# A change to a kernel

A Trainium2 kernel in raw Bass. Each change is traced through the code before it is run; then its result is given, and at the end why.

## The inputs

From the reference program:

~~~python
D_MODEL = 1024
BATCH = 1
SEQ = 1024
DEPTH = 1
DEC_BATCH = 8
DEC_SEQ = 4
PAST_LEN = 2048
PAGE_SIZE = 128
NORM_EPS = 1e-6
SSD_D_INNER = D_MODEL
SSD_HEAD_DIM = 64
SSD_N_HEADS = SSD_D_INNER // SSD_HEAD_DIM
SSD_N_GROUPS = 4
SSD_D_STATE = 128
SSD_CONV = 4
SSD_CHUNK = 128
SSD_CONV_DIM = SSD_D_INNER + 2 * SSD_N_GROUPS * SSD_D_STATE
ATT_WINDOWS = (128, 512, 2048)
ATT_DILATIONS = (1, 4, 16)
ATT_N_GROUPS = 3
ATT_HEADS = 8
ATT_HEAD_DIM = 64
ATT_WIDTH = ATT_HEADS * ATT_HEAD_DIM
ROPE_DIM = ATT_HEAD_DIM // 4
ROPE_THETA = 500000.0
MEM_LEN = 256
MEM_HEADS = 4
MEM_HEAD_DIM = 128
MEM_WIDTH = MEM_HEADS * MEM_HEAD_DIM
N_BRANCHES = 3
IN_SIZES = (SSD_D_INNER, SSD_CONV_DIM, SSD_N_HEADS, ATT_N_GROUPS * 3 * ATT_WIDTH, ATT_WIDTH, MEM_WIDTH, MEM_WIDTH, N_BRANCHES * D_MODEL)
D_IN_PROJ = sum(IN_SIZES)
NEG_INF = -1e30
kernel_name = 'hybrid_ssd_dilated_attn_decoder_step'
~~~

The reference program's inputs, by name, type and shape:

~~~text
x_prompt: float32 [1, 1024, 1024]
x_sample: float32 [8, 4, 1024]
mem_prompt: float32 [1, 256, 1024]
cache_win128_kv: float32 [8, 128, 2, 8, 64]
cache_win512_kv: float32 [8, 512, 2, 8, 64]
cache_win2048_kv: float32 [8, 2048, 2, 8, 64]
cache_mem_kv: float32 [8, 256, 2, 4, 128]
state_conv: float32 [8, 3, 2048]
state_ssm: float32 [8, 16, 64, 128]
norm_in_w: float32 [1024]
w_in: float32 [1024, 12304]
conv_w: float32 [4, 2048]
conv_b: float32 [2048]
dt_bias: float32 [16]
a_log: float32 [16]
d_skip: float32 [16]
ssd_norm_w: float32 [1024]
mem_norm_w: float32 [1024]
w_mem_kv: float32 [1024, 1024]
w_br_ssd: float32 [1024, 1024]
w_br_att: float32 [512, 1024]
w_br_mem: float32 [512, 1024]
w_out: float32 [1024, 1024]
norm_f_w: float32 [1024]
~~~

## The kernel

This version passes the check below. Parts that the changes do not touch are left out, as marked.

~~~python
from contextlib import ExitStack
import numpy as np
import concourse.bass as bass
from concourse import mybir
F32 = mybir.dt.float32
F32R = mybir.dt.float32r
ALU = mybir.AluOpType
ACT = mybir.ActivationFunctionType
AX = mybir.AxisListType.X
P = 128
D = 1024
KT8 = D // P
SEQ = 1024
NB = SEQ // P
BS, TS = 8, 4
NS = BS * TS
TOK = SEQ + NS
MEM = 256
HEADS, HD = 8, 64
AW = HEADS * HD
MH, MD = 4, 128
GROUPS = ((128, 1), (512, 4), (2048, 16))
NG = len(GROUPS)
SH, SP, SG, SN = 16, 64, 4, 128
CONV = 4
CD = D + 2 * SG * SN
C_Z, C_XBC, C_DT = 0, D, D + CD
C_QKV = C_DT + SH
C_ZATT = C_QKV + NG * 3 * AW
C_QMEM = C_ZATT + AW
C_ZMEM = C_QMEM + MH * MD
C_GATE = C_ZMEM + MH * MD
EPS = 1e-6
CW = 256
THIRD = TOK // 3
OROW = AW + 2 * HEADS
HROW = OROW // 2
HH = HEADS // 2
NFT = 48
FT_XBC, FT_GATE, FT_QMEM, FT_ZMEM = 0, 16, 40, 44
# ... lines 41 to 85 left out
CONST, CONST_AT = constants()
NCONST = CONST.shape[1]
NAMES = ['x_prompt', 'x_sample', 'mem_prompt', 'cache_win128_kv', 'cache_win512_kv', 'cache_win2048_kv',
         'cache_mem_kv', 'state_conv', 'state_ssm', 'norm_in_w', 'w_in', 'conv_w', 'conv_b', 'dt_bias', 'a_log',
         'd_skip', 'ssd_norm_w', 'mem_norm_w', 'w_mem_kv', 'w_br_ssd', 'w_br_att', 'w_br_mem', 'w_out', 'norm_f_w']
N_MEM_FILL, N_TAIL_FILL, N_SAMPLE_FILL = 8, 2, 9
PASSES = ((1, 4),)
PASS_AT = {1: 0}
def last_part(y):
    return 2 * y + 1 if y < BS // 2 else 4 * y - BS // 2 - 1
def plan():
    chunks, sched = [], []
    def chunk(kind, detail, src, col):
        chunks.append((kind, detail, src, col))
        return len(chunks) - 1
# ... lines 101 to 108 left out
    def project(n):
        kind = chunks[n][0]
        if kind in ("mk", "mv"):
# ... lines 112 to 120 left out
        return steps
    units = []
    def unit(*u):
        units.append(u)
        return len(units) - 1
    def beside(todo, fillers):
        steps = []
        for n in fillers:
            steps += [[s] for s in project(n) + [("split", n)]]
        return around(todo, steps)
    def heads_steps(qkv):
        steps, waiting = [], []
        for n in qkv:
            kind = chunks[n][0]
            for t in range(NB + 1):
                now = [waiting.pop(0)] if len(waiting) >= 3 or (kind == "v" and waiting) else []
                steps.append(now + [("tok", n, t)])
                if kind != "v" and t < NB:
                    waiting.append(("turn", n, t))
            steps.append([("split", n)])
        return steps
    def around(todo, steps):
        groups = []
        for i in range(len(todo) + 1):
            cur, old = todo[i:i + 1], todo[i - 1:i] if i else []
            groups.append([("scores", a) for a in cur] + [("ptrans", a) for a in old])
            groups.append([("softmax", a) for a in cur])
            groups.append([("pv", a) for a in old])
        return spread(groups, steps)
    def spread(groups, steps):
        out, done = [], 0
        for i, g in enumerate(groups):
            out += g
            upto = len(steps) * (i + 1) // len(groups)
            for step in steps[done:upto]:
                out += step
            done = upto
        return out
    k0, k1, v0, v1 = mem_chunks
    def row_step(i):
        return [("norm_v", i)] + [("norm_h", i - 1)] * (i >= 1) + [("norm_a", i + 1)] * (i < 10) + [("norm_l", i - 2)] * (i >= 2) + [("norm_x", i)]
    T, E, turn = (lambda n, t: ("tok", n, t)), (lambda n, t: ("mem_out", n, t)), (lambda n: ("turn", n, 0))
    L = lambda n: ("low", n)
    between = {2: [("load0", 0)], 3: [("split0", 0)], 4: [("low0", 0), ("load0", 1), T(k0, 0)], 5: [T(k0, 1), E(k0, 0), ("split0", 1)],
               6: [("low0", 1), E(k0, 1), T(k1, 0)], 7: [turn(k0), T(k1, 1), E(k1, 0)], 8: [E(k1, 1), ("turned", k0), ("split", k0)],
               9: [L(k0), ("dt_w",), T(v0, 0), turn(k1)],
               10: [("norm_h", 10), ("norm_l", 9), ("norm_l", 10), ("turned", k1), T(v0, 1), E(v0, 0), ("split", k1), L(k1), E(v0, 1)]}
    sched += [("norm_a", 0)]
    for i in range(11):
        sched += row_step(i) + between.get(i, [])
    sched += [T(v1, 0), T(v1, 1), E(v1, 0), ("split", v0), L(v0), ("dt",), E(v1, 1), ("split", v1), L(v1), ("dt_out",)]
    for n in qm + zm:
        sched += project(n) + [("split", n)]
        if n == qm[0]:
            sched.insert(len(sched) - 4, ("dt_rows",))
    fillers = []
    def take(k):
        got = []
        for _ in range(k):
            if fill_src:
                got.append(chunk(*fill_src.pop(0)))
        return got
    sched += beside([unit("mem", t) for t in range(NB)], take(N_MEM_FILL))
    todo = []
    for g in range(NG):
        for h in range(2):
            qkv = [chunk(k, (g, h), "w_in", C_QKV + g * 3 * AW + j * AW + CW * h) for j, k in enumerate("qkv")]
            if h == 0 and g in PASS_AT:
                sched.insert(len(sched) - 1, ("perm", PASS_AT[g]))
            sched += around(todo, heads_steps(qkv))
            todo = [unit("att", g, b, h) for b in range(NB)]
    sched += beside(todo, take(N_TAIL_FILL))
    sets = []
    for b in range(BS):
        for t in range(TS):
            sets += [("att", b, g, t) for g in (1, 2)]
    sets += [("att", b, 0, None) for b in range(BS)]
    sets += [("mem", b, k, None) for b in range(BS) for k in range(MEM // P)]
    values = []
    for b in range(BS):
        values += [("att", b, g, t) for t in range(TS) for g in (1, 2)] + [("att", b, 0, None)]
    values += [("mem", b, k, None) for b in range(BS) for k in range(MEM // P)]
    part_end = [9 * b + 8 for b in range(BS)] + [9 * BS + 2 * b + 1 for b in range(BS)]
    def gate_steps(k):
        steps = []
        for n in take(k):
            steps += [[s] for s in project(n) + [("split", n)]]
        return steps
    steps = gate_steps(N_SAMPLE_FILL)
# ... lines 210 to 214 left out
        side += [[("sprep", g)], []]
    group, weight = [], 0
    for n, x in enumerate(sets):
        group.append(("skey", n))
        weight += 1
        if weight >= 4:
            side.append(group)
            group, weight = [], 0
    side += [group + [("skey", len(sets))], [("ssoft", 0)], [], [], [("ssoft", 1)], [], [], [("ssoft", 2)], [], []]
    sval = []
    for n in range(len(values)):
        sval.append([("sval", n)])
        sval[-1] += [("sod", x) for x in range(2 * BS) if part_end[x] + 2 == n]
        sval[-1] += [("soT", y) for y in range(5) if part_end[last_part(y)] + 5 == n]
    side += [sum(sval[i:i + 8], []) for i in range(0, len(sval), 8)]
    sched += spread(side, steps)
    steps = gate_steps(1)
    for i, x in enumerate([[("sod", 15)], [("soT", 5)], [("sout", 2)], [], [("ssd_setup",)], [("tail",)], [("ssd_dA",)]]):
        sched += x + steps[i]
    core = []
    for c in range(NB):
        core.append([("ssd", c, 0)] + ([("ssd", c - 1, 5)] if c else []))
        core += [[("ssd", c, 1)], [("ssd", c, 2)]]
        core.append(([("ssd", c - 1, 6)] if c else []) + [("ssd", c, 3)])
        core.append([("ssd", c, 4)])
    core += [[("ssd", NB - 1, 5)], [("ssd", NB - 1, 6)], [("ssd_state",)], [("ssd", NB, 0)]]
    core += [[("ssd", NB, q)] for q in (1, 2, 3)]
    core += [[(q, b)] for b in range(BS) for q in ("ssd_sb", "ssd_sd", "ssd_so")]
    core += [[("ssd_st",)], [("ssd_sy",)]]
    core += [[("ssd", NB, q)] for q in (4, 5, 6)] + [[], []] + [[("yb", k)] for k in range(KT8)]
    n_gate, n_ya = 31, 4
    core[n_gate - 3] += [("yal", k) for k in range(3)]
    for i in range(n_ya):
        core[n_gate + i] += [("yal", k) for k in ((3, 4), (5, 6), (7,), ())[i]]
        core[n_gate + i] += [("ya", 2 * i), ("ya", 2 * i + 1)]
    sched += spread(core[:n_gate], gate_steps(len(fill_src)))
    for x in core[n_gate:n_gate + n_ya]:
        sched += x
    steps = []
    for i in range(4):
        n = chunk("p1", 2 * i, "att+mem", CW * i)
        for f in range(2):
            ft = 2 * i + f
            for br in range(2):
                for j in range(3):
                    steps.append([("p1", n, f, br, j)])
                    if j == 0 and (ft, br) != (0, 0) and ft + br < KT8:
                        steps[-1].append(("p1g", ft + br, 1 - br))
        steps.append([("split", n)])
    sched += spread(core[n_gate + n_ya:], steps)
    for i in range(4):
        n = chunk("p2", 2 * i, "w_br_ssd", CW * i)
        sched += [("p2", n, f, j) for f in range(2) for j in range(3)] + [("split", n)]
    for i in range(4):
        n = chunk("out", i, "w_out", CW * i)
        sched += [("out", n, t) for t in range(NB + 1)] + [("split", n)]
    for s in [s for s in sched if s[0] == "silu" and s[2] == 1]:
        i = sched.index(s)
        sched.insert(i + 3, sched.pop(i))
    for s in [s for s in sched if s[0] == "split" and ("low", s[1]) not in sched]:
        i = sched.index(s)
        later = [k for k in range(i + 1, min(i + 16, len(sched))) if sched[k][0] == "pv" or sched[k][0] == "ssd" and sched[k][2] == 3]
        at = (later[0] if later else i) + 1
        sched.insert(at + (sched[at][0] == "turn" if at < len(sched) else 0), ("low", s[1]))
    return chunks, sched, units, sets, values, part_end
def build_program(nc, io, outs):
    chunks, sched, units, sets, values, part_end = plan()
    n_chunks = len(chunks)
    order = {}
    kinds = {}
    for s in sched:
        order[s] = kinds.setdefault(s[0], 0)
        kinds[s[0]] += 1
    proj = {}
    for s in sched:
        if s[0] in ("tok", "feat", "p1", "p2", "out"):
            proj[s] = len(proj)
    n_act_proj = sum(s[0] in ("tok", "feat") for s in sched)
    slot_of, slot_stores, turned = {}, [], {}
    for s in sched:
        if s[0] != "tok":
            continue
        _, n, t = s
        kind, detail = chunks[n][0], chunks[n][1]
        if kind == "mv" or (kind == "v" and t < NB):
            continue
        slot_of[s] = len(slot_of)
        if kind == "mk" or kind in ("z", "za") or t == NB:
            stores = 1
        elif kind == "q":
            stores = 0
        else:
            g = detail[0]
            stores = ((t == NB - 1), (t % 2), 1)[g]
        slot_stores.append(int(stores))
    for s in sched:
        if s[0] == "turn":
            turned[s] = len(turned)
# ... lines 313 to 319 left out
    stored_before = [[0] * 4]
    for c, k in enumerate(slot_stores):
        row = list(stored_before[-1])
        row[c % 4] += k
# ... lines 324 to 333 left out
    o_use, o_count = {}, 0
    for a, u in enumerate(units):
        o_count += 1
        o_use[a] = o_count - 1
    n_mem = sum(u[0] == "mem" for u in units)
    first_att = {(g, h): n_mem + NB * (2 * g + h) for g in range(NG) for h in range(2)}
    assert all(units[first_att[g, h] + b] == ("att", g, b, h) for g, h in first_att for b in range(NB))
    def half_free(g, h):
        return n_mem if g == 0 else first_att[g - 1, h] + NB
# ... lines 343 to 351 left out
    def place_hi(u, k):
        return ((k - 1) % 6 if k < 6 else 13 - k) if u >= perm_at[0] else k
    def place_lo(u, k):
        return (k - 1) % KT8 if u >= perm_at[0] else k
    with ExitStack() as ctx:
        def sem(name):
            return ctx.enter_context(nc.semaphore(name))
        def sb(stack, name, shape, dt=F32):
            return stack.enter_context(nc.sbuf_tensor(name, shape, dt))
        def dram(name, shape):
            return nc.dram_tensor(name, shape, F32, kind="Internal").ap()
# ... lines 363 to 370 left out
        bank = [ctx.enter_context(nc.psum_tensor(f"bank{i}", [P, 512], F32)) for i in range(8)]
        con = sb(ctx, "con", [P, NCONST])
        def table(name):
            a, b = CONST_AT[name]
            return con[:, a:b]
# ... lines 376 to 439 left out
        QT = sb(area, "QT", [P, 4, SEQ])
        KTt = sb(area, "KT", [P, 4, SEQ])
        V = sb(area, "V", [P, NB, AW])
# ... lines 443 to 451 left out
        NRING = 6
# ... lines 453 to 561 left out
        def wsrc(n):
            _, _, src, col = chunks[n]
            if src == "att+mem":
                halves = [io["w_br_att"][:, col:col + CW], io["w_br_mem"][:, col:col + CW]]
            else:
                halves = [io[src][512 * i:512 * i + 512, col:col + CW] for i in range(2)]
            return [a.rearrange("(k p) n -> p k n", p=P) for a in halves]
        def token_cols(buf, k, g, b):
            if g == 2 and PASSES[PASS_AT.get(2, 0)][1] == 4:
                lo = 2 * P * (b % 4) + b // 4
                return buf[:, k, lo:lo + 2 * P - 1:2]
            return buf[:, k, P * b:P * b + P]
        def kv_rows(g, b, kv, c0, n):
            out = outs[2 + g].rearrange("a t s h d -> (a t) s (h d)")[:, kv, c0:c0 + n]
            if g == 0:
                return [(0, P, out)] if b == NB - 1 else []
            if g == 1:
                return [(0, P, out.rearrange("(i r) c -> r i c", r=4)[b // 2])] if b % 2 else []
            return [(0, P, out.rearrange("(i r) c -> r i c", r=8)[b])]
        def perm_pairs(buf, lo, hi, spare):
            steps = [(buf[:, a, :], buf[:, a + 1, :].bitcast(F32)) for a in range(lo, hi - 1)]
            return steps + [(buf[:, hi - 1, :], spare)]
        def perm_out(i, dst):
            old, new = PASSES[i]
            if old == 4 and new == 8:
                return dst[:, 0:SEQ].rearrange("p (e r n) -> p r e n", e=2, r=4)
            return dst[:, 0:SEQ].rearrange("p (r n) -> p r n", r=new if old == 1 else SEQ // old)
        def perm_in(i, src):
            old, new = PASSES[i]
            if old == 4 and new == 8:
                return src[:, 0:SEQ].rearrange("p (r n e) -> p r e n", e=2, r=4)
            return src[:, 0:SEQ].rearrange("p (n r) -> p r n", r=new if old == 1 else SEQ // old)
        def third_parts(u, j):
# ... lines 595 to 598 left out
            for r in range(4):
                a, b = max(lo, 256 * r), min(hi, 256 * r + 256)
                if a < b:
                    first = 4 * (a - 256 * r) + r
# ... lines 603 to 606 left out
        def feat_done_stores(k):
            return 16 * (k // 2)
        n_qz = 2 * MH
        def qz_stored(eng):
            for j in range(2):
                eng.wait_ge(s_fst[j], 16 * n_qz // 2)
        def kept(ft):
            return qmem[:, ft - FT_QMEM, :] if ft < FT_ZMEM else zmem[:, ft - FT_ZMEM, :]
        def norm_src(i):
            if i < 2:
                return io["mem_prompt"].rearrange("a (n p) d -> (a n) p d", p=P)[i], P
            if i < 10:
                return io["x_prompt"].rearrange("a (n p) d -> (a n) p d", p=P)[i - 2], P
            return io["x_sample"].rearrange("b t d -> (b t) d"), NS
        def norm_dst(i, hi, q):
            ks = slice(4 * q, 4 * q + 4)
            if i < 2:
                return (memTh if hi else memTl)[:, ks, P * i:P * i + P]
            n = P if i < 10 else NS
            return (hTh if hi else hTl)[:, ks, P * (i - 2):P * (i - 2) + n]
        def keys(a):
            u = units[a]
            if u[0] == "mem":
                return 2, None, 0
            _, g, b, _ = u
            if g == 2:
                return 1, "two", b
            if b == 0 or (g == 1 and b % 2 == 0):
                return 1, "diag", b
            return 2, "prev", b - 1
# ... lines 637 to 754 left out
        s_yal = sem("s_yal")
# ... lines 756 to 769 left out
        for n, (kind, b, g, t) in enumerate(sets):
# ... lines 771 to 777 left out
        def keys_evicted(eng, v):
            if on_act[v]:
                eng.wait_ge(s_skA, sum(on_act[:v + 1]))
            else:
                eng.wait_ge(s_skD, v + 1 - sum(on_act[:v + 1]))
        dt_cols = fraw_a[0:2 * SH, 3:3 + TOK]
        def fraw_of(c):
            return fraw_a if c % 2 == 0 else fraw_b
        def kv_loads(i):
            return 16 * len(range(i, 2 * len(sets), NRING))
        def v_hi(n):
            return v_high[:, n % 4, :]
        def v_lo(n):
            return v_low[:, n % 4, :] if n % 4 < 3 else v_last
        def part_bank(x):
            return bank[4 + x % 4]
        def turned_with(x):
            return x // 2 if x < BS else BS // 2 + (x - BS) // 4
        def prev_slot(b):
            return yst[:, :, :] if b % 2 else xflat[:, D:2 * D].rearrange("p (i n) -> p i n", i=8)
        def btb(b):
            return (Lflat if b % 2 == 0 else xflat)[0:NS, 512:1024]
        def sprev(b):
            return state if b % 2 == 0 else xdt
        def snew(b):
            return (Lflat[:, D:2 * D] if b % 2 == 0 else yo[:, :]).rearrange("p (i n) -> p i n", i=8)
        def ya_slot(k):
            return (yraw, acc1, acc0)[k % 3][:, :]
        def acc_of(ft):
            return (acc0, acc1)[ft % 2]
        raw_gates = [chunks[s[1]][1] + s[2] for s in sched[sched.index(("ssd_dA",)):] if s[0] == "feat" and s[3] == 2]
        gate_no, n_sig = {}, 0
        for ft in range(KT8):
# ... lines 811 to 813 left out
        for ft in range(KT8):
            n_sig += FT_GATE + ft in raw_gates
            gate_no["p2", ft] = n_sig
        def yb_slot(k):
            return (yraw2, gate2, acc2)[k % 3][:, :]
        def yst_of(c):
            return yst if c < NB else yst2
        def Lm_of(c, q):
            if c < NB:
                return Lm[:, 4 * q:4 * q + 4, :]
            return Lflat[0:NS, P * q:P * q + P].rearrange("p (h n) -> p h n", h=4)
        def D_of(c, q):
            m = P if c < NB else NS
            return bank[3 + q % 2][0:m, 0:4 * m].rearrange("p (h n) -> p h n", h=4)
# ... lines 828 to 831 left out
        def wait_row_stores(eng, s):
            for i in range(4):
                eng.wait_ge(s_row[i], 16 * stored_before[slots_before[s]][i])
            for i in range(2):
                eng.wait_ge(s_ost[i], 16 * o_stores_before[-1][i])
        def wait_part1_stores(eng):
            eng.wait_ge(s_vst, 16 * v_stores_total)
            for i in range(4):
                eng.wait_ge(s_row[i], 16 * stored_before[-1][i])
            for i in range(2):
                eng.wait_ge(s_fst[i], feat_done_stores(stored_feats["sout", 2] - 2 + 1 - i))
                eng.wait_ge(s_ost[i], 16 * o_stores_before[-1][i])
            for i in range(2):
                eng.wait_ge(s_tail[i], 16 * 16)
        def gates_stored(eng):
            for i in range(2):
                eng.wait_ge(s_fst[i], 16 * ((len(feat_no) - i + 1) // 2))
        def merge_free(eng):
            eng.wait_ge(s_pv, len(units))
        def late_free(eng):
            eng.wait_ge(s_sost, 32 * (NG + 1))
            eng.wait_ge(s_sv, len(sets))
        def last_free(eng):
            eng.wait_ge(s_tls, 16 * 9)
            for i in range(2):
                eng.wait_ge(s_est[i], 16 * BS // 2)
        block = ctx.enter_context(nc.Block())
        @block.sync
        def _(sp):
            def load_prev(b):
                src = io["state_ssm"][b].rearrange("h p n -> (h p) n").rearrange("(i q) n -> q i n", q=P)
                sp.dma_start(prev_slot(b), src).then_inc(s_eld[b % 2], 16)
            def load_gate(ft, br):
                sp.dma_start(gate1[:, br, :], featT[FT_GATE + 8 * (br + 1) + ft]).then_inc(s_g1[br], 16)
            for s in sched:
# ... lines 867 to 888 left out
                elif s[0] == "merge":
                    b = s[1]
                    if b == 0:
                        wait_row_stores(sp, s)
                        sp.wait_ge(s_pv, len(units))
                    if b >= 2:
                        sp.wait_ge(s_mgd, b - 1)
# ... lines 896 to 944 left out
                elif s[0] == "yal":
# ... lines 946 to 948 left out
                    if k >= 3:
                        sp.wait_ge(s_yal, k - 2)
                    sp.dma_start(ya_slot(k), yT[8 + k]).then_inc(s_kv[k % 3], 16)
                    if k == 3:
# ... lines 953 to 962 left out
                elif s[0] == "yb":
# ... lines 964 to 968 left out
                    if k >= 3:
                        sp.wait_ge(s_yal, KT8 + k - 2)
                    sp.dma_start(yb_slot(k), yT[k]).then_inc(s_kv[k % 3], 16)
                elif s[0] == "p2" and s[3] == 0:
                    ft = chunks[s[1]][1] + s[2]
                    if ft == 0:
                        sp.wait_ge(s_yal, KT8 + KT8)
                        for i in range(2):
                            sp.wait_ge(s_p1st[i], 16 * KT8 // 2)
# ... lines 978 to 1184 left out
        def _(act):
            nchain = [0]
            def link(ins):
                nchain[0] += 1
                ins.then_inc(s_act, 1)
                act.wait_ge(s_act, nchain[0])
            def split_hi(n):
                act.wait_ge(s_w, 32 * (n + 1))
                if n >= 2:
                    act.wait_ge(s_pj, chunk_end[n - 2])
                act.activation(w_hi[:, n % 2, :, :], w_raw[:, :, :], ACT.Copy).then_inc(s_whi, 1)
            def value_hi(n):
                q = len(sets) + n
                act.wait_ge(s_kv[q % NRING], 16 * (q // NRING + 1))
                if n >= 4:
                    act.wait_ge(s_sv, n - 3)
                act.activation(v_hi(n), kvring[:, q % NRING, :], ACT.Copy).then_inc(s_vh, 1)
            for s in sched:
# ... lines 1203 to 1415 left out
                elif s[0] == "ya":
                    k = s[1]
                    if k == 0:
                        act.wait_ge(s_pj, n_act_proj)
                    act.wait_ge(s_kv[k % 3], kv_loads(k % 3) + 16 * (k // 3 + 1))
                    act.activation(yAh[:, k, :], ya_slot(k), ACT.Copy).then_inc(s_yah, 1)
# ... lines 1422 to 1514 left out
        def _(dve):
            nchain = [0]
            def link(ins):
                nchain[0] += 1
                ins.then_inc(s_dve, 1)
                dve.wait_ge(s_dve, nchain[0])
            def split_lo(n):
                dve.wait_ge(s_whi, n + 1)
                dve.tensor_tensor(w_lo[:, n % 2, :, :], w_raw[:, :, :], w_hi[:, n % 2, :, :].bitcast(F32),
                                  ALU.subtract).then_inc(s_wlo, 1)
            def value_lo(n):
                q = len(sets) + n
                dve.wait_ge(s_vh, n + 2)
                dve.tensor_tensor(v_lo(n), kvring[:, q % NRING, :], v_hi(n).bitcast(F32), ALU.subtract).then_inc(s_vl, 1)
            zero_col = table("diag")[:, 0:1]
            where = [(g, tok) for _, g, tok in key_prod.values()]
            def sum_heads(x):
                g, tok = where[x]
                dve.wait_ge(s_km, x + 1)
                dve.tensor_reduce(sT[:, g, 8 * tok:8 * tok + 8], prod[:, x % 2, :].rearrange("p (h d) -> p h d", h=HEADS),
                                  AX, ALU.add).then_inc(s_kr, 1)
            link(dve.memset(fraw_a[:, 0:3], 0.0))
            link(dve.memset(dtv[:, P:], 0.0))
            for s in sched:
# ... lines 1539 to 1577 left out
                elif s[0] == "tok" and chunks[s[1]][0] in ("q", "k"):
# ... lines 1579 to 1593 left out
                    dve.tensor_tensor(x[:, :, 0:16], x[:, :, 0:16], tmp, ALU.add).then_inc(s_rope, 1)
                elif s[0] == "turned" or s[0] == "turn" and chunks[s[1]][0] != "mk":
                    s = ("turn", s[1], s[2] if s[0] == "turn" else 0)
                    _, n, t = s
# ... lines 1598 to 1612 left out
                elif s[0] == "perm":
# ... lines 1614 to 1616 left out
                    link(dve.tensor_copy(fstage[:, 1, :], hTl[:, 0, :].bitcast(F32)))
                    for j, (dst, src) in enumerate(perm_pairs(hTl, 0, KT8, fstage[:, 1, :])):
                        if j:
                            dve.wait_ge(s_prml, j)
# ... lines 1621 to 1623 left out
                    link(dve.tensor_copy(fwide[:, 1, :], hTw[:, 6, :].bitcast(F32)))
                    for j, (dst, src) in enumerate(perm_pairs(hTw, 6, KT8, fwide[:, 1, :])):
                        dve.wait_ge(s_prml, KT8 + j)
                        dve.tensor_copy(perm_out(s[1], dst), perm_in(s[1], src))
# ... lines 1628 to 1669 left out
                elif s[0] == "softmax":
                    a = s[1]
                    u = units[a]
                    w = keys(a)[0] * P
                    slot = a % 2
# ... lines 1675 to 1693 left out
                elif s[0] == "ptrans":
# ... lines 1695 to 1699 left out
                    dve.tensor_copy(softT[:, a % 2, 2:4, 0:kb, :],
                                    bank[6][:, 0:2 * kb * P].rearrange("p (h k n) -> p h k n", h=2, k=kb)).then_inc(s_ptD, 1)
                elif s[0] == "pv":
                    a = s[1]
                    u = units[a]
                    o = o_use[a]
                    if u[0] == "mem":
# ... lines 1707 to 1895 left out
                    dve.memset(state[:, :], 0.0).then_inc(s_s0, 1)
                elif s[0] == "ssd_dA":
                    dve.wait_ge(s_ft, 1)
                    dve.tensor_copy(sc[:, 2, 0:P], bank[6][:, 0:P])
                    dve.tensor_copy(sc[0:NS, 2, P:], bank[6][0:NS, P:144])
                    dve.tensor_copy(sc[:, 5, 0:P], bank[6][:, 256:384])
                    dve.tensor_copy(sc[0:NS, 5, P:], bank[6][0:NS, 384:400])
                    link(dve.tensor_copy(cdraw, bank[7][:, 0:64]))
                    dve.tensor_tensor(sc[:, 4, 0:P], sc[:, 5, 0:P], sc[:, 2, 0:P], ALU.subtract)
                    dve.tensor_tensor(sc[0:NS, 4, P:], sc[0:NS, 5, P:], sc[0:NS, 2, P:], ALU.subtract).then_inc(s_s0, 1)
                    dve.wait_ge(s_s0a, 4)
                    dve.tensor_tensor(sc[:, 6, 0:P], sc[:, 0, 0:P], sc[:, 4, 0:P], ALU.mult)
                    link(dve.tensor_tensor(sc[0:NS, 6, P:], sc[0:NS, 0, P:], sc[0:NS, 4, P:], ALU.mult))
                elif s[0] == "ya":
                    k = s[1]
                    dve.wait_ge(s_yah, k + 1)
                    dve.tensor_tensor(yAl[:, k, :], ya_slot(k), yAh[:, k, :].bitcast(F32), ALU.subtract).then_inc(s_yal, 1)
                elif s[0] == "yb":
                    k = s[1]
                    dve.wait_ge(s_yah, KT8 + k + 1)
                    dve.tensor_tensor(yBl[:, k, :], yb_slot(k), yBh[:, k, :].bitcast(F32), ALU.subtract).then_inc(s_yal, 1)
                elif s[0] == "p1":
                    _, n, f, br, j = s
                    ft = chunks[n][1] + f
                    u = proj[s]
                    cols = slice(THIRD * j, THIRD * j + THIRD)
                    dve.wait_ge(s_pj, u + 1)
                    dve.wait_ge(s_g1[br], 16 * (ft + 1))
                    if gate_no["p1", ft, br]:
                        dve.wait_ge(s_gs, gate_no["p1", ft, br])
                    acc1 = acc_of(ft)
                    psum = bank[u % 3][:, 0:THIRD]
                    if br == 0:
                        if ft >= 2 and j == 0:
                            dve.wait_ge(s_p1st[ft % 2], 16 * (ft // 2))
                        elif j == 0:
                            dve.wait_ge(s_yal, KT8)
                        dve.tensor_tensor(acc1[:, cols], psum, gate1[:, 0, cols], ALU.mult).then_inc(s_pjv, 1)
                    else:
                        dve.tensor_tensor(gate1[:, 1, cols], psum, gate1[:, 1, cols], ALU.mult).then_inc(s_pjv, 1)
                        dve.wait_ge(s_pjv, u - n_act_proj + 1)
                        ins = dve.tensor_tensor(acc1[:, cols], acc1[:, cols], gate1[:, 1, cols], ALU.add)
                        if j == 2:
                            ins.then_inc(s_p1, 1)
                            dve.wait_ge(s_p1, ft + 1)
                elif s[0] == "p2":
                    _, n, f, j = s
                    ft = chunks[n][1] + f
                    u = proj[s]
                    x = 3 * ft + j
                    cols = slice(THIRD * j, THIRD * j + THIRD)
                    dve.wait_ge(s_pj, u + 1)
                    dve.wait_ge(s_g2, 32 * (ft + 1))
                    dve.wait_ge(s_gs, gate_no["p2", ft])
                    if x >= 3:
                        dve.wait_ge(s_ml, x - 2)
                    dve.tensor_tensor(yraw2[:, cols], bank[u % 3][:, 0:THIRD], gate2[:, cols], ALU.mult).then_inc(s_pjv, 1)
                    dve.wait_ge(s_pjv, u - n_act_proj + 1)
                    dve.tensor_tensor(yraw2[:, cols], yraw2[:, cols], acc2[:, cols], ALU.add).then_inc(s_m, 1)
                    dve.wait_ge(s_mh, x + 1)
                    ins = dve.tensor_tensor(mTl[:, ft, cols], yraw2[:, cols], mTh[:, ft, cols].bitcast(F32), ALU.subtract).then_inc(s_ml, 1)
                elif s[0] == "ssd":
                    _, c, q = s
                    m = P if c < NB else NS
                    h0 = SH * c
                    per_head = lambda k: sc[0:m, k, h0:h0 + SH].unsqueeze(2).broadcast_to([m, SH, SP])
                    heads = lambda t: t[0:m, :].rearrange("p (h d) -> p h d", h=SH)
                    if q == 0:
                        dve.wait_ge(s_db, c + 1)
                        if c >= 1:
                            dve.wait_ge(s_dM, 4 * c)
                        up = (table("upper") if c < NB else table("upper_s"))[0:m, 0:m]
                        dve.tensor_tensor(CBm[0:m, :, 0:m], bank[6][0:m, 0:4 * m].rearrange("p (g n) -> p g n", g=SG),
# ... lines 1969 to 1985 left out
                    elif q == 3 and c == NB:
                        dve.wait_ge(s_dy, c + 1)
                        dve.wait_ge(s_xt, n_norm + c)
                        for i, o in enumerate((5, 7)):
                            ins = dve.tensor_copy(yy[0:m, 512 * i:512 * i + 512], bank[o][0:m, :])
                        ins.then_inc(s_dyp, 1)
# ... lines 1992 to 1994 left out
                    elif q == 4:
# ... lines 1996 to 2009 left out
                        if c < NB:
                            for i, o in enumerate((5, 7)):
                                ins = dve.tensor_tensor(yy[0:m, 512 * i:512 * i + 512], bank[o][0:m, :], yo[0:m, 512 * i:512 * i + 512], ALU.add)
                            ins.then_inc(s_dyp, 1)
                        else:
                            link(dve.tensor_tensor(yy[0:m, :], yy[0:m, :], yo[0:m, :], ALU.add))
                        def next_state(i):
                            if i == 0:
                                dve.wait_ge(s_pool, 2 * c + 2)
                            dve.wait_ge(s_ds, 2 * c + i + 1)
                            dve.tensor_tensor(state[:, 512 * i:512 * i + 512], state[:, 512 * i:512 * i + 512],
                                              bank[6][:, :], ALU.add).then_inc(s_dsn, 1)
# ... lines 2022 to 2031 left out
                    elif q == 5:
# ... lines 2033 to 2039 left out
                        dve.scalar_tensor_tensor(yy[0:m, :], yy[0:m, :], r, ssdw[0:m, :], ALU.mult, ALU.mult).then_inc(s_xn, 1)
                elif s[0] == "ssd_sd":
                    b = s[1]
                    if b + 1 < BS:
# ... lines 2044 to 2070 left out
        def _(pe):
            ident = table("ident")
            pe.wait_ge(s_const, 32)
            def bank_free(u):
                if u >= 3:
                    pe.wait_ge(s_pjev, u - 2)
            def three(out, xh, xl, wh, wl, nk, signal=None):
                for k in range(nk):
                    pe.matmul(out, xh(k), wh(k), start=(k == 0), stop=False)
                    pe.matmul(out, xh(k), wl(k), start=False, stop=False)
                    ins = pe.matmul(out, xl(k), wh(k), start=False, stop=(k == nk - 1))
                return ins
            def perm_done(k):
                if k < 6:
                    pe.wait_ge(s_prmh, (k - 1) % 6 + 1)
                    pe.wait_ge(s_prml, (k - 1) % KT8 + 1)
                else:
                    pe.wait_ge(s_prml, KT8 + 8 - k)
# ... lines 2089 to 2105 left out
            def sample_off(b):
                pe.wait_ge(s_ec, b + 1)
                for i in range(8):
                    ins = pe.matmul(bank[7][:, NS * i + TS * b:NS * i + TS * b + TS], sprev(b)[:, P * i:P * i + P],
                                    xcs[:, 12 + i // 2, TS * b:TS * b + TS], start=True, stop=True)
                ins.then_inc(s_eo, 1)
            started, early = set(), []
            for s in sched:
# ... lines 2114 to 2205 left out
                elif s[0] == "scores":
                    a = s[1]
                    u = units[a]
                    kb, _, b0 = keys(a)
                    if a >= 1:
# ... lines 2211 to 2229 left out
                elif s[0] == "ptrans":
                    a = s[1]
                    kb = keys(a)[0]
                    if units[a][0] == "mem":
                        pe.wait_ge(s_pn, a + 1)
                    else:
# ... lines 2236 to 2243 left out
                    ins.then_inc(s_pt, 1)
                elif s[0] == "pv":
                    a = s[1]
                    u = units[a]
                    kb, _, b0 = keys(a)
                    o = o_use[a]
# ... lines 2250 to 2270 left out
                elif s[0] == "mturn":
                    b = s[1]
                    if b == 0:
                        pe.wait_ge(s_msk, len(units))
                    if b >= 2:
                        pe.wait_ge(s_mge, b - 1)
# ... lines 2277 to 2280 left out
                elif s[0] == "sprep":
                    g = s[1]
                    pe.wait_ge(s_add, g + 1)
                    if g == 0:
                        pe.wait_ge(s_ptA, len(units))
                        pe.wait_ge(s_ptD, len(units))
                        pe.wait_ge(s_o, o_count)
                        pe.wait_ge(s_mge, NB)
# ... lines 2289 to 2311 left out
                elif s[0] == "skey":
# ... lines 2313 to 2325 left out
                    if v >= 1:
# ... lines 2327 to 2329 left out
                        for i in range(4):
                            if kind == "att":
                                out = bank[7][:, 256:512].rearrange("p (n h) -> p n h", h=HEADS)[:, TS * b:TS * b + TS, 2 * i:2 * i + 2]
                                ins = pe.matmul(out, kset[:, w % 2, i, :], qbd[:, 0, i, TS * b:TS * b + TS, :], start=True, stop=True)
# ... lines 2334 to 2358 left out
                elif s[0] == "sval":
# ... lines 2360 to 2365 left out
                    pe.wait_ge(s_vh, n + 2)
                    x = b if kind == "att" else BS + b
                    first, final = False, n == part_end[x]
                    if n == part_end[x] - (8 if kind == "att" else 1) and x >= 4:
                        pe.wait_ge(s_od, x - 3)
                    if kind == "att":
                        out = part_bank(x)[0:64, :]
                        if (g, t) == (1, 0):
# ... lines 2374 to 2379 left out
                        p = mP[:, g, b, :]
                    pe.matmul(out, p, v_hi(n), start=first, stop=False)
                    pe.wait_ge(s_vl, n + 2)
                    pe.matmul(out, p, v_lo(n), start=False, stop=final).then_inc(s_sv, 1)
                elif s[0] == "soT":
                    x = s[1]
                    pe.wait_ge(s_od, last_part(x) + 1)
                    tok = table("tok_att" if x < BS // 2 else "tok_mem")
                    w = NS // 4 if x < BS // 2 else NS // 2
                    c0 = 32 * x if x < BS // 2 else 128 + 64 * (x - BS // 2)
                    for i in range(4):
                        ins = pe.matmul(bank[3][:, c0 + w * i:c0 + w * i + w], odiag[x % 2][:, P * i:P * i + P], tok, start=True, stop=True)
                    ins.then_inc(s_oT, 1)
                    if x == 0:
                        for i in range(4):
                            ins = pe.transpose(bank[3][:, 256 + NS * i:256 + NS * i + NS], zas[0:NS, P * i:P * i + P], ident[0:NS, 0:NS])
                        ins.then_inc(s_szt, 1)
                elif s[0] == "ssd_dA":
                    pe.wait_ge(s_s0, 3)
                    pe.wait_ge(s_tle, 4)
                    pe.wait_ge(s_so, 1)
                    dA = sc[:, 1, :]
                    pe.matmul(bank[6][:, 0:P], table("upper"), dA[:, 0:P], start=True, stop=True)
                    pe.matmul(bank[6][0:NS, P:144], table("upper_s")[0:NS, :], dA[0:NS, P:], start=True, stop=True)
                    pe.matmul(bank[6][:, 256:384], table("ones"), dA[:, 0:P], start=True, stop=True)
                    pe.matmul(bank[6][0:NS, 384:400], table("same_s")[0:NS, :], dA[0:NS, P:], start=True, stop=True)
                    for i in range(8):
                        ins = pe.matmul(bank[7][:, 8 * i:8 * i + 8], yo[0:NS, P * i:P * i + P], table("same_b")[0:NS, :], start=True, stop=True)
                    ins.then_inc(s_ft, 1)
                elif s[0] in ("p1", "p2", "out"):
                    n = s[1]
                    slot = n % 2
                    u = proj[s]
                    if n not in started:
                        started.add(n)
                        pe.wait_ge(s_wlo, n + 1)
                    if s[0] == "p1" and u == n_act_proj:
                        pe.wait_ge(s_yal, KT8)
                    if s[0] == "p2" and s[2:] == (0, 0) and chunks[n][1] == 0:
                        pe.wait_ge(s_yal, KT8 + KT8)
                        pe.wait_ge(s_tle, 4)
                    if s[0] == "out" and out_no[s] == 0:
                        pe.wait_ge(s_ml, 3 * KT8)
                    if u - 3 < n_act_proj:
                        pe.wait_ge(s_pjev, u - 2)
                    else:
                        pe.wait_ge(s_pjv, u - 2 - n_act_proj)
                    if s[0] == "out":
                        t = s[2]
                        m = P if t < NB else NS
                        c0 = P * t
                        ins = three(bank[u % 3][0:m, 0:CW], lambda k: mTh[:, k, c0:c0 + m], lambda k: mTl[:, k, c0:c0 + m],
                                    lambda k: w_hi[:, slot, k, :], lambda k: w_lo[:, slot, k, :], KT8)
                    else:
                        f, j = s[2], s[-1]
                        k0 = 4 * s[3] if s[0] == "p1" else 0
                        yh, yl = (yAh, yAl) if s[0] == "p1" else (yBh, yBl)
                        ins = three(bank[u % 3][:, 0:THIRD],
                                    lambda k: w_hi[:, slot, k0 + k, P * f:P * f + P], lambda k: w_lo[:, slot, k0 + k, P * f:P * f + P],
                                    lambda k: yh[:, k0 + k, THIRD * j:THIRD * j + THIRD], lambda k: yl[:, k0 + k, THIRD * j:THIRD * j + THIRD],
                                    4 if s[0] == "p1" else KT8)
                    ins.then_inc(s_pj, 1)
                elif s[0] == "ssd":
                    _, c, q = s
                    m = P if c < NB else NS
                    h0 = SH * c
                    x = xc if c < NB else xcs
                    if q == 0:
                        pe.wait_ge(s_xc, 16 * (c + 1))
                        if c == 0:
                            pe.wait_ge(s_s0, 4)
                        else:
                            pe.wait_ge(s_dyp, c)
                            pe.wait_ge(s_dsn, 2 * min(c, NB))
                            if c == NB:
                                pe.wait_ge(s_fs, 2)
# ... lines 2456 to 2478 left out
                        def state_part(i):
                            if i == 0:
                                pe.wait_ge(s_dcb, c + 1)
                            else:
                                pe.wait_ge(s_dsn, 2 * c + 1)
                            for g in (2 * i, 2 * i + 1):
                                ins = pe.matmul(bank[6][:, 256 * (g % 2):256 * (g % 2) + 256], btok[:, P * g:P * g + P],
                                                xdec[:, 256 * g:256 * g + 256], start=True, stop=True)
                            ins.then_inc(s_ds, 1)
# ... lines 2488 to 2511 left out
                elif s[0] == "ssd_state":
# ... lines 2513 to 2516 left out
                    ins.then_inc(s_ft, 1)
                elif s[0] == "ssd_sb":
                    b = s[1]
                    pe.wait_ge(s_eld[b % 2], 16 * (b // 2 + 1))
# ... lines 2521 to 2528 left out
                    ins.then_inc(s_et, 1)
                elif s[0] == "ssd_sd":
                    b = s[1]
                    pe.wait_ge(s_eb, b + 1)
# ... lines 2533 to 2554 left out
OUTS = [(1, SEQ, D), (BS, TS, D), (1, 128, 2, HEADS, HD), (1, 512, 2, HEADS, HD), (1, SEQ, 2, HEADS, HD),
        (1, MEM, 2, MH, MD), (1, CONV - 1, CD), (1, SH, SP, SN), (BS, TS, 2, HEADS, HD), (BS, TS, 2, HEADS, HD),
        (BS, TS, 2, HEADS, HD), (BS, CONV - 1, CD), (BS, SH, SP, SN)]
def kernel(**inputs):
    import concourse.bacc as bacc
    from concourse.bass_utils import run_bass_kernel_spmd
    nc = bacc.Bacc("TRN2", target_bir_lowering=False, num_devices=1)
    arrays = {f"in_{name}": np.ascontiguousarray(inputs[name]) for name in NAMES}
    arrays["in_const"] = CONST
    io = {name[3:]: nc.dram_tensor(name, a.shape, mybir.dt.from_np(a.dtype), kind="ExternalInput").ap()
          for name, a in arrays.items()}
    outs = [nc.dram_tensor(f"out_{i}", shape, F32, kind="ExternalOutput").ap() for i, shape in enumerate(OUTS)]
    build_program(nc, io, outs)
    r = run_bass_kernel_spmd(nc, [arrays], core_ids=[0])
    return tuple(r.results[0][f"out_{i}"] for i in range(len(OUTS)))
~~~

## The check

Each version is built for the chip and then run in the instruction-level simulator with its race detector on. The run must end, and the outputs must be finite and agree with the reference within bounds. A version can fail by a data race, a semaphore race, a deadlock, NaN or inf, wrong values, a read of memory that it has not written, or a refusal by the build. The simulator fills memory that was never written with NaN and refuses most reads of bytes that still belong to an earlier tile. The race detector takes semaphore waits and drains, with what follows from them, as order. Queue order serves between TensorE's matmuls and transposes, except in the row-tile case below; on another engine it does not order a compute instruction's write after an earlier compute instruction's read, whatever the distance. It also counts as data races, when nothing orders them, two engines on one PSUM bank and 32-partition quadrant, reads included; two matmuls from different row tiles of one tiling mode into one bank and quadrant; and two Pool instructions in which different Q7 cores both read or both write the same 16 partitions, the cores being counted from each operand's start partition. A wait on an engine's compute instruction covers its earlier compute instructions. Most reads of SBUF or PSUM bytes last written under another tensor's name are refused, padding included.

## Change 1, to the kernel above

~~~diff
--- before.py
+++ after.py
@@ -248,8 +248,6 @@
         core[n_gate + i] += [("yal", k) for k in ((3, 4), (5, 6), (7,), ())[i]]
         core[n_gate + i] += [("ya", 2 * i), ("ya", 2 * i + 1)]
     sched += spread(core[:n_gate], gate_steps(len(fill_src)))
-    for x in core[n_gate:n_gate + n_ya]:
-        sched += x
     steps = []
     for i in range(4):
         n = chunk("p1", 2 * i, "att+mem", CW * i)
@@ -261,7 +259,20 @@
                     if j == 0 and (ft, br) != (0, 0) and ft + br < KT8:
                         steps[-1].append(("p1g", ft + br, 1 - br))
         steps.append([("split", n)])
-    sched += spread(core[n_gate + n_ya:], steps)
+    def fill(k):
+        out = []
+        while steps and (k or steps[0][0][0] == "split"):
+            k -= steps[0][0][0] != "split"
+            out += steps.pop(0)
+        return out
+    for i, x in enumerate(core[n_gate:n_gate + n_ya]):
+        sched += x + fill((0, 0, 1, 2)[i])
+    for x in core[n_gate + n_ya:-16]:
+        kind = x[0][0]
+        sched += x + fill(0 if kind == "ssd_sd" or kind == "ssd_sb" and x[0][1] % 2 else 1)
+    for x, k in zip(core[-16:], (1, 1, 1, 2, 2, 1, 1, 1) + (2, 1) * 4):
+        sched += x + fill(k)
+    sched += sum(steps, [])
     for i in range(4):
         n = chunk("p2", 2 * i, "w_br_ssd", CW * i)
         sched += [("p2", n, f, j) for f in range(2) for j in range(3)] + [("split", n)]
@@ -273,7 +284,7 @@
         sched.insert(i + 3, sched.pop(i))
     for s in [s for s in sched if s[0] == "split" and ("low", s[1]) not in sched]:
         i = sched.index(s)
-        later = [k for k in range(i + 1, min(i + 16, len(sched))) if sched[k][0] == "pv" or sched[k][0] == "ssd" and sched[k][2] == 3]
+        later = [k for k in range(i + 1, min(i + 16, len(sched))) if sched[k][0] == "pv" and units[sched[k][1]][0] == "att" or sched[k][0] == "ssd" and sched[k][2] == 3]
         at = (later[0] if later else i) + 1
         sched.insert(at + (sched[at][0] == "turn" if at < len(sched) else 0), ("low", s[1]))
     return chunks, sched, units, sets, values, part_end
@@ -1929,7 +1940,7 @@
                         if ft >= 2 and j == 0:
                             dve.wait_ge(s_p1st[ft % 2], 16 * (ft // 2))
                         elif j == 0:
-                            dve.wait_ge(s_yal, KT8)
+                            dve.wait_ge(s_yal, KT8 - 2 if ft == 0 else KT8)
                         dve.tensor_tensor(acc1[:, cols], psum, gate1[:, 0, cols], ALU.mult).then_inc(s_pjv, 1)
                     else:
                         dve.tensor_tensor(gate1[:, 1, cols], psum, gate1[:, 1, cols], ALU.mult).then_inc(s_pjv, 1)
@@ -2413,7 +2424,9 @@
                     if n not in started:
                         started.add(n)
                         pe.wait_ge(s_wlo, n + 1)
-                    if s[0] == "p1" and u == n_act_proj:
+                    if s[0] == "p1" and s[2:] == (0, 0, 0) and chunks[n][1] == 0:
+                        pe.wait_ge(s_yal, 4)
+                    if s[0] == "p1" and s[2:] == (0, 1, 0) and chunks[n][1] == 0:
                         pe.wait_ge(s_yal, KT8)
                     if s[0] == "p2" and s[2:] == (0, 0) and chunks[n][1] == 0:
                         pe.wait_ge(s_yal, KT8 + KT8)
~~~

### Trace

1. Hunks in order.
 - The plan no longer appends `core[31:35]` bare. The p1 `steps` list is built first.
 - `fill(k)` pops k p1 steps plus any `split` at the head. It is applied after `core[31..34]` with counts 0, 0, 1, 2, after `core[35:-16]` with 0 or 1, and after the last 16 entries with a fixed list.
 - The search for a `low` place now counts a `pv` only for an `att` unit.
 - DVE p1 for ft 0 waits `s_yal` 6 instead of 8 before writing acc0.
 - PE p1 waits `s_yal` 4 at (f, br, j) = (0,0,0) and 8 at (0,1,0), first chunk only, on banks u%3.

2. Are any p1 steps lost or doubled?
 - There are 4·2·2·3 = 48 p1 steps and 4 splits.
 - `core` has 40 entries for c = 0..7, then 4, 3, 24, 2, 3, 2 empty and 8 yb, so 86. The last 16 are indices 70..85: `ssd_so` 7, `ssd_st`, `ssd_sy`, three ssd, two empty, eight yb.
 - `x[0][0]` is read only on 35..69, and both empty lists lie outside that range.
 - Fills: 3 in the ya part. In 35..69, 35 entries less 8 `ssd_sd` and 4 odd `ssd_sb` give 23. The tail gives 10 + 12 = 22. The sum is 48.
 - After the 48th, k is 0 and the loop still takes the last split. `sum(steps, [])` is then empty. Every step appears once, in its old relative order, so `proj` numbers p1 as before, above all feats.

3. The opening schedule by hand.
 - `core[31]` is ssd(6,1), then yal 3, 4 and ya 0, 1. `core[32]` is ssd(6,2), yal 5, 6, ya 2, 3.
 - `core[33]` is ssd(5,6), ssd(6,3), yal 7, ya 4, 5, then p1(0,0,0). `core[34]` is ssd(6,4), ya 6, 7, then p1(0,0,1) and (0,0,2).
 - `core[35]` is ssd(7,0), ssd(6,5), then p1(0,1,0).

4. Does PE read unwritten yA columns?
 - For br = 0, `k0 = 4 * s[3]` is 0, so it reads `yAh` and `yAl` slots 0..3.
 - `s_yal` 4 comes from the fourth DVE subtract, after `dve.wait_ge(s_yah, k + 1)`, so ACT's slots 0..3 are covered too.
 - Steps (0,0,1) and (0,0,2) read the same four slots. For br = 1, k0 is 4; (0,1,0) is its first reader and waits 8, and PE is in order thereafter.
 - ACT and DVE meanwhile write slots 4..7, disjoint from what PE reads.

5. Can DVE overwrite acc0 while a ya slot is live?
 - `ya_slot` cycles yraw, acc1, acc0: acc0 serves k = 2 and 5, acc1 serves 1, 4 and 7.
 - ft 0 uses `acc_of(0)` = acc0. Its last reads are ACT's and DVE's at k = 5, and its last load is k = 5.
 - `s_yal` 6 is the increment of the k = 5 subtract, which waited for `s_yah` 6, which waited for the load. DVE's own earlier read is covered by that wait too, so queue order is not needed.
 - ft 1 writes acc1 and still waits 8, past k = 7. `KT8 - 2` is exact.

6. Does the early p1 deadlock DVE?
 - DVE meets p1(0,0,0) after ya 0..5, so `s_yal` can reach 6.
 - It waits `s_pj`; PE's step waits 4, below what DVE has issued. yal 6 waits `s_yal` 4 and yal 7 waits 5, both reached, so ACT can proceed to ya 6 and 7 even if the left-out sigmoid lies behind them.
 - For (0,0,1), DVE comes after ya 7, and PE needs nothing new. (0,1,0) waits 8, already issued by DVE.

7. Banks.
 - p1 takes `bank[u % 3]`, banks 0 to 2. The first three uses wait `s_pjev` n_act_proj − 2 onward, so each old bank has been evicted. u = n_act_proj + 3 waits `s_pjv` 1, the DVE read of the first.
 - The printed ssd work beside it uses banks 3 to 7: `D_of` is 3 and 4, yy reads 5 and 7, and the state uses 6. The Trainium skill's PSUM page makes a collision a matter of one bank and quadrant between engines; disjoint banks avoid it.

8. Gates.
 - gate1 for ft 0 is not loaded by `p1g`: (0,0) is excluded, and (0,1,0) issues `p1g(1,0)`. Its load seems to hang on yal k = 3, whose body is left out; its place in the schedule did not move, and it precedes p1(0,0,0).
 - DVE waits `s_g1[br]`, and `s_gs` where `gate_no` is nonzero, before reading. Its gate1 write at br = 1 follows `s_pj`, which carries `s_yal` 8.

9. Acc stores.
 - ft 2 waits `s_p1st[0]` 16, fed from ft 0's store after `s_p1` 1. This is ordered as before, whatever the spacing. The last ft, 7, waits `s_p1st[1]` 48, ft 5's store.

10. Weights.
 - p1 chunk 0's split now falls after `core[43]` (3 + 9 steps). ssd(8,3) at `core[46]` lies within 16 entries, so its `low` goes behind that.
 - The opening of the schedule suggests that a `split` prepares the chunk two ahead, needed only at step 25. PE also waits `s_wlo` n+1 on first use, so a late low stalls rather than misreads.

11. The `low` filter.
 - Beside memory units, low now directly follows its split unless an att pv is within 16. DVE then waits `s_whi`, raised by ACT's split, which is earlier in the schedule.
 - That ACT step waits `s_pj` of chunk n−2, so overwriting the w_lo slot is covered. No wait points forward in the schedule. `units[sched[k][1]]` is an integer index, since a pv entry is `("pv", a)`.

12. yb now starts after 36 p1 steps rather than about 43.
 - Its slots are yraw2, gate2 and acc2, distinct by name from acc0, acc1 and gate1.
 - Its first wait is left out. The printed p2 waits, `s_yal` 16 and `s_p1st` 64 each, still follow all p1.

13. Weighing: no printed line yields a fault. The riskiest new access is DVE's write of acc0 at p1(0,0,0) while ya 6 and 7 are pending; `dve.wait_ge(s_yal, KT8 - 2 if ft == 0 else KT8)` closes it. Some risk stays in left-out SP and ACT waits around yb and the first gates. The forecast is a pass.

Verdict before the run: it passes the check (chance of passing: 85 in 100).

### Result

The version passed the check. It also gave the right result on a Trainium2 chip.

## Why change 1 passed

A near version deadlocked:

~~~text
DeadlockException: Deadlock detected!
simulate(): machine quiescent with 13 timeline(s) still parked — deadlock:
  Core 0: PE is stuck at I-23042 (EventSemaphore, just before kernel.py:2090): s_yal (Sem253) is 15 and must be >= 16. Everything found on this core that adds to it has run; DVE I-8868 (TensorTensor, kernel.py:1927) is the last in program order.
  Core 0: SP is stuck at I-795 (EventSemaphore, just before kernel.py:991): s_yal (Sem253) is 15 and must be >= 16. Everything found on this core that adds to it has run; DVE I-8868 (TensorTensor, kernel.py:1927) is the last in program order.
  Core 0: ACT is stuck at I-4499 (Activation, kernel.py:1513): s_g2 (Sem206) is 0 and must be >=
~~~

From that version to this one:

~~~diff
--- before.py
+++ after.py
@@ -270,6 +270,6 @@
     for x in core[n_gate + n_ya:-16]:
         kind = x[0][0]
-        sched += x + fill(0 if kind == "ssd_sd" else 1)
-    for x, k in zip(core[-16:], (1, 1, 1, 2, 2, 1, 1) + (2, 1) * 4):
+        sched += x + fill(0 if kind == "ssd_sd" or kind == "ssd_sb" and x[0][1] % 2 else 1)
+    for x, k in zip(core[-16:], (1, 1, 1, 2, 2, 1, 1, 1) + (2, 1) * 4):
         sched += x + fill(k)
     sched += sum(steps, [])
~~~

The easiest place to break is `for x, k in zip(core[-16:], ...)`, because `zip` stops at the shorter argument and raises nothing. `core` has 40 + 4 + 3 + 24 + 2 + 3 + 2 + 8 = 86 entries. The last 16 run from `("ssd_so", 7)` to `("yb", 7)`. The passing tuple `(1, 1, 1, 2, 2, 1, 1, 1) + (2, 1) * 4` has 8 + 8 = 16 counts, so every entry reaches `sched`.

The near version's tuple has 7 + 8 = 15 counts, so `("yb", 7)` is dropped. `s_yal` then gets 8 increments from ya and 7 from yb. That is the message's "15 and must be >= 16": PE and SP park at their p2 waits for `KT8 + KT8`. ACT's wait on `s_g2` at 0 likely follows from SP being parked.

The other differing line, the odd `ssd_sb` count, only moves p1 steps. The near demand is 3 + 27 + 21 = 51 for 48 steps, and `while steps` stops there; the passing demand is exactly 48. The deciding rule, that `zip` truncates, comes from the code. The message shows the missing increment.

The early p1 is kept right by the `s_yal` waits of 4 and 8 on PE and of `KT8 - 2` on DVE, past the last use of acc0 at ya 5.

The trace in hindsight. Step 2 comes nearest. It places the last 16 entries correctly and sums their counts as "10 + 12 = 22", which needs 16 counts, but it asks only whether p1 steps are lost. It never asks whether `zip` drops a core entry, the risk the near version met. Steps 4 to 6 close the early reads and the acc0 write correctly.

Step 12 is false: "rather than about 43". The old `spread` put 43 of 52 list entries before the first yb, three of them splits, so 40 p1 steps; 36 is right for the new plan.

Steps 8, 10, 11 and 12 rest partly on left-out lines: the first gate load, the split's target, ACT's split and yb's first wait. The pass settles those doubts for the simulator, and the chip run gave a right result.

To carry over. When a scheduling plan pairs a list of steps with a hand-written tuple through `zip`, count both: a short tuple silently drops the last steps, and with them the semaphore increments that later waits count on.
